# A change to a kernel

A Trainium2 kernel in Tile. Each change is traced through the code before it is run; then its result is given, and at the end why.

## The inputs

From the reference program:

~~~python
D_MODEL = 1024
BATCH = 1
SEQ = 256
DEPTH = 1
HG_HEADS = 8
HG_KEY_DIM = 128
HG_VAL_DIM = D_MODEL // HG_HEADS
HG_KEY = HG_HEADS * HG_KEY_DIM
HG_VAL = HG_HEADS * HG_VAL_DIM
HG_CHUNK = 64
SG_GROUPS = 8
SG_GROUP_DIM = 64
SG_WIDTH = SG_GROUPS * SG_GROUP_DIM
SG_CHUNK = 128
FFN_HIDDEN = ((8 * D_MODEL // 3 + 255) // 256) * 256
PLE_DIM = 256
EPS = 1e-6
IN_SPLITS = (HG_KEY, HG_KEY, HG_KEY, HG_VAL, HG_VAL, SG_WIDTH, SG_WIDTH, D_MODEL, D_MODEL)
N_IN = HG_KEY * 3 + HG_VAL * 2 + SG_WIDTH * 2 + D_MODEL * 2
HEAD_DIM_A = 64
N_HEADS_A = 8
WIDTH_A = N_HEADS_A * HEAD_DIM_A
DILATED_BRANCHES = ((128, 1), (512, 4), (2048, 16))
N_HEADS_B = 8
QK_NOPE_DIM = 64
QK_ROPE_DIM = 32
V_HEAD_DIM = 64
QK_HEAD_DIM_B = QK_NOPE_DIM + QK_ROPE_DIM
Q_LORA_RANK = 768
KV_LORA_RANK = 256
WIDTH_B = N_HEADS_B * V_HEAD_DIM
ROPE_THETA = 10000.0
MIX_WIDTH = WIDTH_A + WIDTH_B
D_FF = 4 * D_MODEL
REL_BUCKETS = 32
REL_MAX_DIST = 2048
Q_BLOCK = 128
IN_WIDTH = sum(IN_SPLITS_2)
def setup_inputs(seed=0):
    out = dict(first_inputs(seed))
    for name, value in second_inputs(seed + 1).items():
        if name != "x":
            out[name + "_2"] = value
    return out
def setup_inputs(seed=0):
    import zlib
    import numpy as np
    out = dict(_drawn_inputs(seed))
    spreads = {}
    factors = {'sg_ln_b': 5.306,
     'norm_mix_g_2': 5.322,
     'qnorm_a_g_2': 8.0,
     'knorm_a_g_2': 8.0,
     'cq_norm_g_2': 8.0,
     'ckv_norm_g_2': 8.0,
     'qnorm_b_g_2': 8.0,
     'knorm_b_g_2': 8.0,
     'norm_ffn_g_2': 5.669}
    for name, (base, spread) in spreads.items():
        noise = np.random.default_rng([zlib.crc32(name.encode()), seed]).standard_normal(out[name].shape)
        drawn = base * np.exp(spread * noise) if base else spread * noise
        out[name] = __import__('jax').numpy.asarray(drawn.astype(out[name].dtype))
    for name, factor in factors.items():
        out[name] = (out[name] * factor).astype(out[name].dtype)
    return out
~~~

## The kernel

This version passes the check below. Parts that the changes do not touch are left out, as marked.

~~~python
import math
from contextlib import ExitStack
import numpy as np
import concourse.bass as bass
import concourse.tile as tile
from concourse import mybir
from concourse._compat import with_exitstack
F32 = mybir.dt.float32
F32R = mybir.dt.float32r
BF16 = mybir.dt.bfloat16
I32 = mybir.dt.int32
U32 = mybir.dt.uint32
# ... lines 13 to 15 left out
PSUM = bass.MemoryType.PSUM
DRAM = bass.MemoryType.DRAM
P = 128
S = 256
NT = S // P
D = 1024
EPS = 1e-6
TINY = float(np.finfo(np.float32).tiny)
NEG = -1e30
# ... lines 25 to 27 left out
def cols(a, b, step=512, k0=0, k1=None):
    return [(c, min(step, b - c), k0, k1) for c in range(a, b, step)]
WEIGHTS = {
# ... lines 31 to 46 left out
    "w_uq_2": (768, cols(0, 768, 384)),
    "w_ukv_2": (256, cols(0, 1024)),
    "w_o_2": (1024, cols(0, 1024, 512, 4, 8) + cols(0, 1024, 512, 0, 4)),
# ... lines 50 to 52 left out
def units(name):
    k, blocks = WEIGHTS[name]
    out, off = {}, 0
    for c0, n, ka, kb in blocks:
        kb = kb or k // P
        for k0 in range(ka, kb, 1024 // n):
            nk = min(1024 // n, kb - k0)
            out.setdefault((c0, ka), []).append((off, k0, nk, n))
            off += P * nk * n
    return out
def packed(name, w):
    parts = []
    for (c0, _), pieces in units(name).items():
        for off, k0, nk, n in pieces:
            sub = w[k0 * P : (k0 + nk) * P, c0 : c0 + n].reshape(nk, P, n)
            parts.append(sub.transpose(1, 0, 2).reshape(-1))
    return np.concatenate(parts)
def t5_bucket(dist):
    dist = np.asarray(dist, dtype=np.int64)
    safe = np.maximum(dist, 1).astype(np.float32)
    large = 16 + (np.log(safe / 16) / math.log(2048 / 16) * 16).astype(np.int64)
    return np.where(dist < 16, dist, np.minimum(large, 31))
def constants():
    ident = np.eye(P, dtype=np.float32)
    flip = ident[::-1].copy()
    r = np.arange(P)
    masks = np.zeros((P, len(LEVELS), 64), np.uint32)
    for i, m in enumerate(LEVELS):
        a, b = r[:, None] % 64, r[None, :64]
        masks[:, i, :] = (a // (2 * m) == b // (2 * m)) & (a // m != b // m)
    inv = (1.0 / (np.float32(10000.0) ** (np.arange(0, 32, 2, dtype=np.float32) / np.float32(32)))).astype(np.float32)
    inv = np.broadcast_to(inv, (P, 16)).copy()
    d = 255 - np.arange(384)
    live = (d >= 0) & (d < S)
    mult = (d <= 128).astype(int) + ((d % 4 == 0) & (d <= 512)) + (d % 16 == 0)
    ok = live & (mult > 0)
    hot = np.zeros((33, 384), np.float32)
    b = t5_bucket(np.maximum(d, 0))
    hot[b[ok], np.nonzero(ok)[0]] = 1.0
    hot[32] = np.where(ok, np.log(np.maximum(mult, 1)), NEG).astype(np.float32)
    causal = np.where(r[None, :] <= r[:, None], 0.0, NEG).astype(np.float32)
    return {
        "c_f": np.concatenate([ident, flip, causal, inv], axis=1),
        "c_mask": masks.reshape(P, -1),
# ... lines 97 to 99 left out
def tile_kernel(ctx, tc, a, dbg=None):
    nc = tc.nc
    act = nc.scalar.activation
    ve = nc.vector
    def dump(name, ap):
        if dbg is not None and name in dbg:
            nc.gpsimd.dma_start(dbg[name], ap)
    const = ctx.enter_context(tc.tile_pool(name="const", bufs=1))
    wraw = ctx.enter_context(tc.tile_pool(name="wraw", bufs=5))
    whl = ctx.enter_context(tc.tile_pool(name="whl", bufs=5))
    small = ctx.enter_context(tc.tile_pool(name="small", bufs=2))
    slots = ctx.enter_context(tc.tile_pool(name="slots", bufs=12))
    psa = ctx.enter_context(tc.tile_pool(name="psa", bufs=5, space=PSUM))
    psm = ctx.enter_context(tc.tile_pool(name="psm", bufs=3, space=PSUM))
    uid = [0]
    def nm(s):
        uid[0] += 1
        return f"{s}_{uid[0]}"
    WOFF = 400
    def stream(name, c0, ka=0):
        out = []
        for off, k0, nk, n in units(name)[c0, ka]:
            w = nk * n
            with tc.high_priority(offset=WOFF):
                raw = wraw.tile([P, 1024], F32, tag="raw", name=nm("raw"))
                hi = whl.tile([P, 1024], F32R, tag="hi", name=nm("hi"))
                lo = whl.tile([P, 1024], F32R, tag="lo", name=nm("lo"))
                nc.sync.dma_start(raw[:, :w], a[name][off : off + P * w].rearrange("(p x) -> p x", p=P))
                split((hi[:, :w], lo[:, :w]), raw[:, :w])
            for i in range(nk):
                sl = slice(i * n, (i + 1) * n)
# ... lines 131 to 146 stand in the diff
        i0 = max(0, len(ws) - 8) if skew else len(ws)
        steps = [(i, t) for i in range(i0) for t in range(NT)]
        steps += [(i, t) for t in range(NT) for i in range(i0, len(ws))]
        for i, t in steps:
            kt, hi, lo, n = ws[i]
            st, sp = first and i == 0, last and i == len(ws) - 1
            xh, xl = (z[:, t * P : (t + 1) * P] for z in xT[kt])
            mm = nc.tensor.matmul(ps[t][:, :n], xh, hi, start=st, stop=False)
            if t and i == i0:
                tc.keep_in_program_order(mm)
            nc.tensor.matmul(ps[t][:, :n], xh, lo, start=False, stop=False)
            nc.tensor.matmul(ps[t][:, :n], xl, hi, start=False, stop=sp)
            if (t == NT - 1 or i >= i0) and i % 2:
                pump()
    def mm_feat(ws, xT, ps):
        n = ws[0][3]
        for i, (kt, hi, lo, _) in enumerate(ws):
            st, sp = i == 0, i == len(ws) - 1
            xh, xl = xT[kt]
            for m in range(n // P):
                o = ps[m // 2][:, (m % 2) * S : (m % 2 + 1) * S]
                sl = slice(m * P, (m + 1) * P)
# ... lines 169 to 173 left out
    def tok_block(name, c0, xT, skew=False):
        ps = [acc() for _ in range(NT)]
        mm_tok(stream(name, c0), xT, ps, skew)
        return ps
    def feat_block(name, c0, xT):
        n = units(name)[c0, 0][0][3]
        ps = [acc() for _ in range(n // 256)]
        mm_feat(stream(name, c0), xT, ps)
        return ps
    def slot(shape, dtype=F32, tag="b4"):
        return slots.tile(shape, dtype, tag=tag, name=nm("b"))
    def split(dst, src):
        return (
            act(dst[0], src, AF.Copy),
            ve.tensor_tensor(dst[1], src, dst[0].bitcast(F32), ALU.subtract),
        )
    def parts(kt, alloc=None):
        groups = []
        for k in range(0, kt, 4):
            n = min(4, kt - k)
            groups.append(tuple((alloc or slot)([P, n, S], F32R) for _ in range(2)))
        return groups, [tuple(z[:, k % 4] for z in groups[k // 4]) for k in range(kt)]
    def transpose_in(groups, src, t, g0, n):
        for i in range(0, n, 4):
            c = min(4, n - i)
            ps = psm.tile([P, 512], F32, tag="ms", name=nm("tp"))
            for j in range(c):
# ... lines 201 to 210 stand in the diff
        jk = small.tile([P, 1024], BF16, tag="jk", name=nm("jk"), bufs=1)
        act(jk[:, : x.shape[-1]], x, AF.Square, scale=float(width) ** -0.5, accum_out=ss)
    def rstd(pieces, width):
        ss = small.tile([P, 2], F32, tag="ss", name=nm("ss"), bufs=4)
        r = small.tile([P, 1], F32, tag="r1", name=nm("r"), bufs=6)
        sum_sq(pieces[0], width, ss[:, 0:1])
        nc.gpsimd.tensor_scalar(ss[:, 0:1], ss[:, 0:1], EPS, None, ALU.add)
        if len(pieces) == 2:
            sum_sq(pieces[1], width, ss[:, 1:2])
            nc.gpsimd.tensor_tensor(ss[:, 0:1], ss[:, 0:1], ss[:, 1:2], ALU.add)
        last[0] = nc.gpsimd.tensor_tensor(r, ss[:, 0:1], nhalf[:, 0:1], ALU.pow)
        return r
    def rows(*names):
        ns = [a[n].shape[0] for n in names]
        w = sum(ns)
        g = small.tile([P, 1024 if w > 256 else w], F32, tag="gb" if w > 256 else f"gb{w}", name=nm("g"))
        out, o = [], 0
        for name, n in zip(names, ns):
            with tc.high_priority(offset=900):
                nc.sync.dma_start(g[:, o : o + n], a[name].rearrange("(o n) -> o n", o=1).to_broadcast([P, n]))
            out.append(g[:, o : o + n])
            o += n
        return out if len(out) > 1 else out[0]
    HALF = [slice(j * 512, (j + 1) * 512) for j in range(2)]
    def crit():
        return tc.high_priority(offset=4000)
    def s512():
        return small.tile([P, 512], F32, tag="s512", name=nm("y"), bufs=3)
    def load_x():
        x = [slot([P, D]) for _ in range(NT)]
# ... lines 241 to 243 left out
    def scaled(x, r, g, t, groups):
        for j in range(2):
            y = s512()
            if r is None:
# ... lines 248 to 250 left out
            transpose_in(groups, y, t, j, 4)
    pre = ctx.enter_context(tc.tile_pool(name="pre", bufs=1))
    drp = ctx.enter_context(tc.tile_pool(name="drp", bufs=1, space=DRAM))
    plx = ctx.enter_context(ExitStack())
    plp = plx.enter_context(tc.tile_pool(name="plp", bufs=1))
    pw = [plp.tile([P, D], F32, name=f"pw{t}") for t in range(NT)]
    def ple_block(j):
        ps = tok_block("w_ple", 512 * j, pT)
        for t in range(NT):
            act(pw[t][:, HALF[j]], ps[t], AF.Copy)
    WOFF = 0
    with tc.high_priority(offset=10**6):
        x0 = load_x()
        g_row = small.tile([P, 1024], F32, tag="gb", name="g_row")[0:1]
        nc.scalar.dma_start(g_row, a["norm_mix_pre"].rearrange("(o n) -> o n", o=1))
        ident = const.tile([P, P], F32, name="ident")
        nc.scalar.dma_start(ident, a["c_f"][:, :P])
        praw = s512().rearrange("p (k s) -> p k s", k=2)
        nc.scalar.dma_start(praw, a["pT"].rearrange("(k p) s -> p k s", p=P))
        c_f = const.tile([P, 2 * P + 16], F32, name="c_f")
        nhalf = const.tile([P, 8], F32, name="nhalf")
        nc.gpsimd.memset(nhalf, -0.5)
        ones = const.tile([1, P], F32, name="ones")
        nc.gpsimd.memset(ones, 1.0)
        g0 = []
        for j in range(2):
            g0.append(acc())
            nc.tensor.matmul(g0[j], ones, g_row[:, HALF[j]], start=True, stop=True)
        hG, hT = parts(8)
        for t in range(NT):
            r = rstd([x0[t]], D)
            for j in range(2):
                y = s512()
                ve.scalar_tensor_tensor(y, x0[t][:, HALF[j]], r, g0[j], ALU.mult, ALU.mult)
                transpose_in(hG, y, t, j, 4)
        pG, pT = parts(2)
# ... lines 287 to 293 stand in the diff
    WOFF = 400
    flip = c_f[:, :P]
    causal = c_f[:, P : 2 * P]
    inv_freq = c_f[:, 2 * P :]
    lb = const.tile([P, 16], F32, name="lb")
    lb1 = const.tile([P, 16], F32, name="lb1")
    gam = fm[:, 0:16]
    mx = const.tile([P, 16], F32, name="mx")
    ve.tensor_tensor(mx, gam, gam, ALU.max)
    ve.tensor_tensor(mx, gam, mx, ALU.subtract)
    ex = const.tile([P, 16], F32, name="ex")
    act(ex, mx, AF.Exp)
    rx = const.tile([P, 16], F32, name="rx")
    ve.reciprocal(rx, ex)
    ve.tensor_tensor(ex, ex, rx, ALU.mult)
    ve.tensor_tensor(lb, ex, ex, ALU.subtract)
    ve.tensor_scalar(lb1, lb, -1.0, 1.0, ALU.mult, ALU.add)
    mix = ctx.enter_context(ExitStack())
    gla = mix.enter_context(tc.tile_pool(name="gla", bufs=2))
    def gla_inputs(grp):
        sets = []
        for i in range(2):
            sets.append((
                gla.tile([P, 4, 2, S], F32, tag="G", name=nm("G")),
                gla.tile([P, 2, 2, S], F32, tag="T0", name=nm("T0")),
                gla.tile([P, 2, S], F32, tag="q", name=nm("q")),
            ))
        ps = feat_block("w_in", grp * 512, hT)
        if grp == 0:
            ple_block(1)
        for i in range(2):
            q = sets[i][2]
            v = ps[i].rearrange("p (h s) -> p h s", h=2)
            sg = gla.tile([P, 2, S], F32, tag="sg", name=nm("sg"))
            act(sg, v, AF.Sigmoid)
            ve.tensor_tensor(q, v, sg, ALU.mult)
        for d in range(2):
            ps = feat_block("w_in", 1024 * (1 + d) + grp * 512, hT)
            for i in range(2):
                G, T0, q = sets[i]
                v = ps[i].rearrange("p (h s) -> p h s", h=2)
                sg = gla.tile([P, 2, S], F32, tag="sg", name=nm("sg"))
                act(T0[:, d], v, AF.Sigmoid)
                act(sg, v, AF.Sigmoid, scale=-1.0)
                for h in range(2):
                    c = d * 8 + grp * 4 + i * 2 + h
                    act(T0[:, d, h], T0[:, d, h], AF.Identity, scale=lb1[:, c : c + 1], bias=lb[:, c : c + 1])
                    act(G[:, 3 * d, h], sg[:, h], AF.Copy, scale=lb1[:, c : c + 1])
# ... lines 342 to 344 left out
    def mixed(G, arr, astep, h, start, m, size):
        base = G[:, arr, h, start : start + 1]
        dims = [list(base.ap[0]), [2 * m, size // (2 * m)], [astep * 2 * S + m, 2], [1, m]]
        return bass.AP(base.tensor, base.offset, dims)
    def at_blocks(AT, p0, p1, t0, n):
        base = AT[p0:p1, 0, 0, t0 : t0 + 1]
        return bass.AP(base.tensor, base.offset, [list(base.ap[0]), [2 * S + P, 2], [S, 2], [1, n]])
    def gla_scores(st3, AT):
        G, T, q = st3
        C = gla.tile([P, 4, 64], F32, tag="C", name=nm("C"))
        ks = gla.tile([P, 2, S], F32, tag="ks", name=nm("ks"), bufs=1)
        ve.tensor_tensor(ks, G[:, 0], G[:, 3], ALU.add)
        def scores(fn):
            ps = psm.tile([P, 4, 64], F32, tag="ms", name=nm("sc"))
# ... lines 359 to 367 left out
        def update(m):
            w = S // m
            for r in range(2):
# ... lines 371 to 374 left out
                dims, tdims = [list(base.ap[0]), [2 * S, 2]], [list(tb.ap[0]), [2 * w, 2]]
                if m == 64:
                    dims += [[S, 2], [1, m]]
# ... lines 378 to 385 left out
            Tn = gla.tile([P, 2, 2, w // 2], F32, tag=f"T{2 * m}", name=nm("T"), bufs=1)
# ... lines 387 to 391 left out
        ps = scores(lambda h, o, b: (at(ks, h, o, b), at(q, h, o, b)))
        act(C, ps, AF.Copy)
        yield
        for li, m in enumerate(LEVELS):
            kx = gla.tile([P, 2, S], F32, tag="kx", name=nm("kx"), bufs=2)
            act(kx.rearrange("p h (b r m) -> p (h b) r m", r=2, m=m), mixed(G, 0, 3, 0, 0, m, 2 * S), AF.Copy)
            ps = scores(lambda h, o, b: (at(kx, h, o, b), mixed(G, 1, 1, h, o + b, m, 64)))
            ve.copy_predicated(C, c_mask[:, li].unsqueeze(1).to_broadcast([P, 4, 64]), ps)
            T = update(m)
            yield
        ps = scores(lambda h, o, b: (G[:, 3 if b else 0, h, o + b : o + b + 64], G[:, 1 if b else 2, h, o + 64 - b : o + 128 - b]))
        for b in range(2):
            pr = slice(b * 64, (b + 1) * 64)
            act(at_blocks(AT, b * 64, b * 64 + 64, b * 64, 64), C[pr].rearrange("p (t h) x -> p t h x", t=2), AF.Copy)
            act(at_blocks(AT, b * 64, b * 64 + 64, 64 - b * 64, 64), ps[pr].rearrange("p (t h) x -> p t h x", t=2), AF.Copy)
        update(64)
        yield
        ps = psm.tile([P, 2, 2, P], F32, tag="ms", name=nm("sc"))
        for h in range(2):
            nc.tensor.matmul(ps[:, 0, h], G[:, 0, h, 0:P], G[:, 2, h, P:], start=True, stop=True)
# ... lines 412 to 422 stand in the diff
        for t in range(NT):
            po = psm.tile([P, 4, P], F32, tag="ms", name=nm("po"))
            for h in range(4):
                c = (grp * 4 + h) * P
                for s in range(NT):
                    nc.tensor.matmul(
                        po[:, h], ATs[h // 2][:, s, h % 2, t * P : (t + 1) * P], v_sb[s][:, c : c + P],
                        start=s == 0, stop=s == NT - 1,
                    )
            ss = small.tile([P, 4], F32, tag="sso", name=nm("ss"), bufs=2)
            for h in range(4):
                jk = small.tile([P, 1024], BF16, tag="jk", name=nm("jk"), bufs=1)
                act(jk[:, :P], po[:, h], AF.Square, scale=P ** -0.5, accum_out=ss[:, h : h + 1])
            r = power(ss, 4)
            for h in range(4):
                c = (grp * 4 + h) * P
                z = gz[t][:, c : c + P]
# ... lines 440 to 446 stand in the diff
        ps = tok_block("w_in", 3072 + 512 * j, hT)
        for t in range(NT):
            act(v_sb[t][:, HALF[j]], ps[t], AF.Copy)
    lng, lnb = rows("sg_ln_g", "sg_ln_b")
    swT = slot([P, 8, P])
    nc.gpsimd.dma_start(swT, a["sg_wT"].rearrange("p (g t) -> p g t", g=8))
    sv, u_sb = slot([P, NT, 512]), slot([P, NT, 512])
    ps = tok_block("w_in", 5632, hT)
    for t in range(NT):
        s0 = small.tile([P, 1], F32, tag="s0", name=nm("s0"))
        act(sv[:, t], ps[t], AF.Gelu, accum_out=s0)
        mu = small.tile([P, 1], F32, tag="mu", name=nm("mu"))
        nc.gpsimd.tensor_scalar(mu, s0, -1.0 / 512, None, ALU.mult)
        ve.tensor_scalar(sv[:, t], sv[:, t], mu, None, ALU.add)
        r = rstd([sv[:, t]], 512)
        ve.scalar_tensor_tensor(sv[:, t], sv[:, t], r, lng, ALU.mult, ALU.mult)
        ve.tensor_tensor(sv[:, t], sv[:, t], lnb, ALU.add)
    ps = tok_block("w_in", 5120, hT)
# ... lines 465 to 467 left out
    for gg in range(2):
        pg = psm.tile([P, 4, 2, 64], F32, tag="ms", name=nm("pg"))
        for g in range(4):
            gi = gg * 4 + g
            nc.tensor.matmul(pg[:, g], swT[:, gi], sv[:, :, gi * 64 : (gi + 1) * 64], start=True, stop=True)
        for g in range(4):
            gi = gg * 4 + g
            uu = u_sb[:, :, gi * 64 : (gi + 1) * 64]
            ve.scalar_tensor_tensor(uu, pg[:, g], fm[:, 16 + gi : 17 + gi], uu, ALU.add, ALU.mult)
# ... lines 477 to 479 left out
    sets1 = gla_inputs(1)
    hgn = rows("hg_norm")
    gz = [slot([P, D]) for _ in range(NT)]
    for j in range(2):
        ps = tok_block("w_in", 4096 + 512 * j, hT)
        for t in range(NT):
            z = gz[t][:, HALF[j]]
            sg = s512()
            act(sg, ps[t], AF.Sigmoid)
            ve.tensor_tensor(z, ps[t], sg, ALU.mult)
            ve.tensor_tensor(z, z, hgn[:, HALF[j]], ALU.mult)
        if j == 0:
# ... lines 492 to 498 stand in the diff
        for t in range(NT):
            act(m_b[t][:, HALF[j]], ps[t], AF.Sigmoid)
    for j in range(2):
        ps = tok_block("w_b", 512 * j, bT)
        for t in range(NT):
            z = m_b[t][:, HALF[j]]
            ve.tensor_tensor(z, ps[t], z, ALU.mult)
    sga = [slot([P, D]) for _ in range(NT)]
    for j in range(2):
        ps = tok_block("w_in", 6144 + 512 * j, hT)
        for t in range(NT):
            act(sga[t][:, HALF[j]], ps[t], AF.Sigmoid)
    drain()
    with crit():
        gla_out(AT1, 1)
# ... lines 514 to 521 left out
    for j in range(2):
        ps = tok_block("w_a", 512 * j, aT, skew=j == 1)
        with crit():
            for t in range(NT):
                z = sga[t][:, HALF[j]]
                ve.tensor_tensor(z, ps[t], z, ALU.mult)
                ve.tensor_tensor(z, z, m_b[t][:, HALF[j]], ALU.add)
                transpose_in(mG, z, t, j, 4)
    def residual_norm(xn, ps, x, g, t):
        r = rstd([ps[0][t], ps[1][t]], D)
        for j in range(2):
            z = xn[t][:, HALF[j]]
            ve.scalar_tensor_tensor(z, ps[j][t], r, g[:, HALF[j]], ALU.mult, ALU.mult)
            ve.tensor_tensor(z, z, x[t][:, HALF[j]], ALU.add)
    gpost = rows("norm_mix_post")
    ps = [tok_block("w_out", 512 * j, mT, skew=True) for j in range(2)]
    g2 = rows("norm_ffn_pre")
    x1 = [slot([P, D]) for _ in range(NT)]
    h2G, h2T = parts(8)
    with crit():
        for t in range(NT):
            residual_norm(x1, ps, x0, gpost, t)
# ... lines 544 to 550 stand in the diff
        nc.gpsimd.dma_start(pos_i, a["positions_2"].rearrange("(t p) -> p t", p=P))
        pos_f = pre.tile([P, NT], F32, name="pos_f")
        ve.tensor_copy(pos_f, pos_i)
        ang = pre.tile([P, NT, 16], F32, name="ang")
        for t in range(NT):
            ve.tensor_scalar(ang[:, t], inv_freq, pos_f[:, t : t + 1], None, ALU.mult)
        MAGIC = 12582912.0
        C1, C2 = 6.28125, 0.00193500518798828125
        C3 = 2.0 * math.pi - C1 - C2
        kk = pre.tile([P, NT, 16], F32, name="kk")
        ve.tensor_scalar(kk, ang, 1.0 / (2.0 * math.pi), MAGIC, ALU.mult, ALU.add)
        ve.tensor_scalar(kk, kk, -MAGIC, None, ALU.add)
        for c in (C1, C2, C3):
            ve.scalar_tensor_tensor(ang, kk, -c, ang, ALU.mult, ALU.add)
        PI = 3.1415925
        ve.tensor_scalar(kk, ang, math.pi / 2, None, ALU.is_gt)
        ve.tensor_scalar(trig[:, 0], ang, math.pi / 2, None, ALU.add)
        ve.scalar_tensor_tensor(trig[:, 0], kk, -2.0 * math.pi, trig[:, 0], ALU.mult, ALU.add)
# ... lines 569 to 574 stand in the diff
        nc.gpsimd.dma_start(rb[0:32], a["rel_bias_2"])
        hot = s512()[:33, :384]
        nc.gpsimd.dma_start(hot, a["c_hot"])
        yield
        pb = psm.tile([P, 512], F32, tag="ms", name="pb")
        nc.tensor.matmul(pb[:8, :384], rb, hot, start=True, stop=True)
        vec = s512()[:8, :384]
        act(vec, pb[:8, :384], AF.Copy)
        vd = drp.tile([8, 384], F32, name="vd")
        nc.gpsimd.dma_start(vd, vec)
        toe = [slot([P, 4, S]) for _ in range(2)]
        va = vd[:]
        for i in range(2):
            nc.gpsimd.dma_start(toe[i], bass.AP(va.tensor, va.offset + i * 4 * 384, [[1, P], [384, 4], [1, S]]))
        yield
        for i in range(4):
            pb = psm.tile([P, 512], F32, tag="ms", name=nm("pb"))
            nc.tensor.matmul(pb, flip, toe[i // 2][:, 2 * (i % 2) : 2 * (i % 2) + 2], start=True, stop=True)
            act(bias_a[:, 2 * i : 2 * i + 2], pb.rearrange("p (h s) -> p h s", h=2), AF.Copy)
    def hidden(pool, n_slots=0):
        left = [n_slots]
        def alloc(shape, dtype):
            left[0] -= 1
            return slot(shape, dtype) if left[0] >= 0 else pool.tile(shape, dtype, tag=nm("hid"), name=nm("hid"))
        return alloc
    ffx = ctx.enter_context(ExitStack())
    ffp = ffx.enter_context(tc.tile_pool(name="ffp", bufs=1))
    fft = ffx.enter_context(tc.tile_pool(name="fft", bufs=2))
    r2 = [rstd([x1[t]], D) for t in range(NT)]
    rep = ffp.tile([P, S], F32, name="rep")
    rep2 = rep.unsqueeze(1).to_broadcast([P, 2, S])
    hidG, hid = parts(FF1 // P, hidden(ffp))
    tabs = tables()
    for c0, n, _, _ in cols(0, FF1):
        if c0 == 0:
            pg = tok_block("w_gate", c0, h2T, skew=True)
            sgs = []
            for t in range(NT):
                sg, gt = fft.tile([P, 512], F32, tag="sg", name=nm("sg")), s512()
                act(sg, pg[t], AF.Sigmoid, scale=r2[t])
                act(gt, pg[t], AF.Copy, scale=r2[t])
                ve.tensor_tensor(sg, gt, sg, ALU.mult)
                sgs.append(sg)
            pu = tok_block("w_up", c0, h2T, skew=True)
# ... lines 619 to 621 left out
            for t in range(NT):
                pr = psm.tile([P, P], F32, tag="ms", name=nm("pr"))
                nc.tensor.matmul(pr, r2[t].to_broadcast([P, P]), ident, start=True, stop=True)
                act(rep[:, t * P : (t + 1) * P], pr, AF.Copy)
            continue
        if c0 >= 1024 and tabs is not None:
            with ExitStack() as es:
                for ins in (*marks, last[0]):
                    es.enter_context(tc.issue_after(ins.ins))
                next(tabs, None)
        pg = feat_block("w_gate", c0, h2T)
        sgs = []
        for i in range(n // 256):
# ... lines 635 to 639 left out
            sgs.append(sg.rearrange("p (k s) -> p k s", k=2))
# ... lines 641 to 646 left out
    gpost = rows("norm_ffn_post")
    ps = [tok_block("w_down", 512 * j, hid, skew=j == 1) for j in range(2)]
    x2 = [slot([P, D]) for _ in range(NT)]
# ... lines 650 to 656 left out
    gm2 = rows("norm_mix_g_2")
    x3 = [slot([P, D]) for _ in range(NT)]
    xG, xT = parts(8)
    ps = [tok_block("w_ple_gate", 512 * j, x2T, skew=True) for j in range(2)]
    with crit():
        for t in range(NT):
            for j in range(2):
                sg = s512()
                act(sg, ps[j][t], AF.Sigmoid)
                ve.tensor_tensor(sg, sg, pw[t][:, HALF[j]], ALU.mult)
                ve.tensor_tensor(x3[t][:, HALF[j]], sg, x2[t][:, HALF[j]], ALU.add)
            scaled(x3[t], None, gm2, t, xG)
    r3 = [rstd([x3[t]], D) for t in range(NT)]
    plx.close()
    atx = ctx.enter_context(ExitStack())
# ... lines 672 to 692 stand in the diff
            ve.scalar_tensor_tensor(ck, ck, r, gkv, ALU.mult, ALU.mult)
            transpose_in(cqG, cq, t, 0, 6)
            transpose_in(ckG, ck, t, 0, 2)
    def qkv_block(j):
        z = slot([P, NT, 512])
        ps = tok_block("w_in_2", 512 * j, xT)
# ... lines 699 to 742 stand in the diff
        nmx = small.tile([P, 8], F32, tag="nmx", name=nm("nmx"))
        den = small.tile([P, 8], F32, tag="den", name=nm("den"))
        rd = small.tile([P, 8], F32, tag="rd", name=nm("rd"))
        po = psm.tile([P, 4, P], F32, tag="ms", name=nm("po"))
        for h0 in range(0, 8, 2 * c):
            pair = [psm.tile([P, c, n], F32, tag="ms", name=nm("lg")) for _ in range(2)]
            for h in range(c):
# ... lines 750 to 833 stand in the diff
                ve.tensor_tensor(hx[t][:, HALF[j]], ps[j][t], x3[t][:, HALF[j]], ALU.add)
            scaled(hx[t], None, g3, t, h3G)
    atx.close()
    ffx = ctx.enter_context(ExitStack())
    ffp = ffx.enter_context(tc.tile_pool(name="ffq", bufs=1))
    fft = ffx.enter_context(tc.tile_pool(name="ffu", bufs=2))
    r4 = []
    for t in range(NT):
        r = rstd([hx[t]], D)
        rr = small.tile([P, 1], F32, tag="r1", name=nm("rr"), bufs=6)
        nc.gpsimd.tensor_tensor(rr, r, r, ALU.mult)
        r4.append(rr)
    hG, hid = parts(FF2 // P, hidden(ffp, 4))
    for c0, n, _, _ in cols(0, FF2):
        if c0 == 0:
            ps = tok_block("w_ff1_2", c0, h3T, skew=True)
# ... lines 850 to 855 left out
            continue
        ps = feat_block("w_ff1_2", c0, h3T)
# ... lines 858 to 862 left out
    for j in range(2):
        ps = tok_block("w_ff2_2", 512 * j, hid, skew=j == 1)
        for t in range(NT):
            y = s512()
            ve.scalar_tensor_tensor(y, ps[t], r4[t], hx[t][:, HALF[j]], ALU.mult, ALU.add)
            nc.scalar.dma_start(a["out"][t * P : (t + 1) * P, HALF[j]], y)
ROWS = (
    "norm_mix_pre", "hg_norm", "sg_ln_g", "sg_ln_b", "norm_mix_post", "norm_ffn_pre", "norm_ffn_post",
    "norm_mix_g_2", "qnorm_a_g_2", "knorm_a_g_2", "cq_norm_g_2", "ckv_norm_g_2", "qnorm_b_g_2",
    "knorm_b_g_2", "norm_ffn_g_2",
)
def laid_out(inputs):
    g = {k: np.asarray(v) for k, v in inputs.items()}
    out = {"x": g["x"].reshape(S, D), "pT": np.ascontiguousarray(g["p"].reshape(S, 256).T)}
    for name, (k, _) in WEIGHTS.items():
        out[name] = packed(name, g[name].reshape(k, -1))
# ... lines 879 to 884 stand in the diff
    out["rel_bias_2"] = g["rel_bias_2"]
    out.update(constants())
    return out
def kernel(**inputs):
    import concourse.bacc as _bacc
    from concourse.bass_utils import run_bass_kernel_spmd as _run
    nc = _bacc.Bacc("TRN2", target_bir_lowering=False, num_devices=1)
    arrays, args = {}, {}
    for name, v in laid_out(inputs).items():
        arrays[f"in_{name}_dram"] = v
        args[name] = nc.dram_tensor(f"in_{name}_dram", v.shape, mybir.dt.from_np(v.dtype), kind="ExternalInput").ap()
    args["out"] = nc.dram_tensor("out_0_dram", (S, D), F32, kind="ExternalOutput").ap()
# ... lines 897 to 899 left out
    return r.results[0]["out_0_dram"].reshape(1, S, D)
~~~

## The check

Each version is built for the chip and then run in the instruction-level simulator with its race detector on. The run must end, and the outputs must be finite and agree with the reference within bounds. A version can fail by a data race, a semaphore race, a deadlock, NaN or inf, wrong values, a read of memory that it has not written, or a refusal by the build. The simulator fills memory that was never written with NaN and refuses most reads of bytes that still belong to an earlier tile. Tile gives a tile its slot at its first write; tiles of one tag take their slots in the order in which the code first writes them, while other ready work may be reordered; a deadlock over slots is found when the kernel is built.

## Change 1, to the kernel above

~~~diff
--- before.py
+++ after.py
@@ -131,16 +131,19 @@
                 out.append((k0 + i, hi[:, sl], lo[:, sl], n))
         return out
     side, credit, last = [], [0.0, 1.0], [None, None]
+    def step():
+        if side:
+            g = side.pop(0)
+            if next(g, side) is not side:
+                side.append(g)
     def pump():
         credit[0] += credit[1]
         while credit[0] >= 1.0:
             credit[0] -= 1.0
-            if side and next(side[0], side) is side:
-                side.pop(0)
+            step()
     def drain():
         while side:
-            if next(side[0], side) is side:
-                side.pop(0)
+            step()
     def acc():
         return psa.tile([P, 512], F32, tag="acc", name=nm("acc"))
     def mm_tok(ws, xT, ps, skew=False, first=True, last=True):
@@ -201,10 +204,10 @@
                 nc.tensor.transpose(ps[:, j * P : (j + 1) * P], src[:, (i + j) * P : (i + j + 1) * P], ident)
             v = ps[:, : c * P].rearrange("p (k x) -> p k x", k=c)
             split([z[:, :, t * P : (t + 1) * P] for z in groups[g0 + i // 4]], v)
-    def power(ms, w):
+    def power(ms, w, eps=EPS, more=0.0):
         e = small.tile([P, w], F32, tag=f"e{w}", name=nm("e"), bufs=4)
         r = small.tile([P, w], F32, tag=f"r{w}", name=nm("r"), bufs=4)
-        nc.gpsimd.tensor_scalar(e, ms, EPS, None, ALU.add)
+        nc.gpsimd.tensor_scalar(e, ms, more, eps, ALU.add, ALU.add)
         nc.gpsimd.tensor_tensor(r, e, nhalf[:, :w], ALU.pow)
         return r
     def sum_sq(x, width, ss):
@@ -287,7 +290,7 @@
         split(pG[0], praw)
         ple_block(0)
         nc.sync.dma_start(c_f, a["c_f"][:, P:])
-        fm = const.tile([P, 24], F32, name="fm")
+        fm = const.tile([P, 28], F32, name="fm")
         nc.sync.dma_start(fm, a["fm"])
         c_mask = const.tile([P, len(LEVELS), 64], U32, name="c_mask")
         nc.sync.dma_start(c_mask, a["c_mask"].rearrange("p (l x) -> p l x", l=len(LEVELS)))
@@ -412,11 +415,6 @@
             nc.tensor.matmul(ps[:, 1, h], G[:, 3, h, P:], G[:, 1, h, 0:P], start=True, stop=True)
         base = AT[:, 0, 0, P : P + 1]
         act(bass.AP(base.tensor, base.offset, [list(base.ap[0]), [2 * S - P, 2], [S, 2], [1, P]]), ps, AF.Copy)
-    def both(a, b):
-        for _ in zip(a, b):
-            yield
-        for g in (a, b):
-            yield from g
     def gla_at():
         return gla.tile([P, 2, 2, S], F32, tag="AT", name=nm("AT"), bufs=3)
     def gla_out(ATs, grp):
@@ -440,7 +438,7 @@
                 ve.scalar_tensor_tensor(z, po[:, h], r[:, h : h + 1], z, ALU.mult, ALU.mult)
     sets0 = gla_inputs(0)
     AT0, AT1 = [gla_at() for _ in range(2)], []
-    side.append(both(*(gla_scores(s, A) for s, A in zip(sets0, AT0))))
+    side.extend(gla_scores(s, A) for s, A in zip(sets0, AT0))
     credit[:] = [0.0, 0.4]
     v_sb = [slot([P, D]) for _ in range(NT)]
     for j in range(2):
@@ -492,7 +490,7 @@
             drain()
             gla_out(AT0, 0)
             AT1 += [gla_at() for _ in range(2)]
-            side.append(both(*(gla_scores(s, A) for s, A in zip(sets1, AT1))))
+            side.extend(gla_scores(s, A) for s, A in zip(sets1, AT1))
     m_b = [slot([P, D]) for _ in range(NT)]
     for j in range(2):
         ps = tok_block("w_in", 7168 + 512 * j, hT)
@@ -544,7 +542,8 @@
             scaled(x1[t], None, g2, t, h2G)
     mix.close()
     trig = pre.tile([P, 2, NT, 16], F32, name="trig")
-    cos, sin = trig[:, 0], trig[:, 1]
+    rot_g = pre.tile([P, 2, 2, 2, NT, 16], F32, name="rot_g")
+    gain = pre.tile([P, 2], F32, name="gain")
     bias_a = pre.tile([P, 8, S], F32, name="bias_a")
     def tables():
         pos_i = pre.tile([P, NT], I32, name="pos_i")
@@ -569,6 +568,13 @@
         ve.tensor_copy(trig[:, 1], ang)
         ve.tensor_scalar(trig, trig, PI, -PI, ALU.min, ALU.max)
         act(trig, trig, AF.Sin)
+        for d, name in enumerate(("qnorm_b_g_2", "knorm_b_g_2")):
+            g = rows(name)
+            for i in range(2):
+                gi = g[:, 64 + 16 * i : 80 + 16 * i].unsqueeze(1).unsqueeze(1).to_broadcast([P, 2, NT, 16])
+                ve.tensor_tensor(rot_g[:, d, i], trig, gi, ALU.mult)
+        for i in range(2):
+            ve.tensor_tensor(gain[:, i : i + 1], fm[:, 24 + 2 * i : 25 + 2 * i], fm[:, 25 + 2 * i : 26 + 2 * i], ALU.mult)
         yield
         rb = pre.tile([33, 8], F32, name="rb")
         ve.memset(rb[32:33], 1.0)
@@ -672,21 +678,24 @@
     atp = atx.enter_context(tc.tile_pool(name="atp", bufs=1))
     att = atx.enter_context(tc.tile_pool(name="att", bufs=2))
     gq, gkv = rows("cq_norm_g_2"), rows("ckv_norm_g_2")
-    qg, kg, qga, kga = (rows(n) for n in ("qnorm_b_g_2", "knorm_b_g_2", "qnorm_a_g_2", "knorm_a_g_2"))
     def q8(shape, dtype):
         return att.tile(shape, dtype, tag="q8", name=nm("q8"), bufs=2)
-    cs = [atp.tile([P, 1056], F32, name=f"cs{t}") for t in range(NT)]
+    cs = att.tile([P, NT, 1024], F32, tag="L1", name="cs", bufs=1)
+    kr = atp.tile([P, NT, 32], F32, name="kr")
     for i in range(3):
         ps = tok_block("w_in_2", 1536 + 352 * i, xT, skew=i == 0)
         for t in range(NT):
-            act(cs[t][:, 352 * i : 352 * (i + 1)], ps[t][:, :352], AF.Copy, scale=r3[t])
+            n = 352 if i < 2 else 320
+            act(cs[:, t, 352 * i : 352 * i + n], ps[t][:, :n], AF.Copy, scale=r3[t])
+            if i == 2:
+                act(kr[:, t], ps[t][:, 320:352], AF.Copy, scale=r3[t])
     cq8 = [q8([P, 6, S], F32R) for _ in range(2)]
     cqG = [[z[:, 0:4] for z in cq8], [z[:, 4:6] for z in cq8]]
     cqT = [tuple(z[:, k] for z in cq8) for k in range(6)]
     ckG, ckT = parts(2, lambda sh, dt: atp.tile(sh, dt, tag=nm("ck"), name=nm("ck")))
     with crit():
         for t in range(NT):
-            cq, ck = cs[t][:, :768], cs[t][:, 768:1024]
+            cq, ck = cs[:, t, :768], cs[:, t, 768:]
             r = rstd([cq], 768)
             ve.scalar_tensor_tensor(cq, cq, r, gq, ALU.mult, ALU.mult)
             r = rstd([ck], 256)
@@ -699,44 +708,24 @@
         for t in range(NT):
             act(z[:, t], ps[t], AF.Copy, scale=r3[t])
         return z
-    qa = qkv_block(0)
-    qb = atp.tile([P, NT, 8, 96], F32, name="qb")
-    for j in range(2):
-        ps = tok_block("w_uq_2", 384 * j, cqT)
-        for t in range(NT):
-            act(qb[:, t, 4 * j : 4 * j + 4], ps[t][:, :384].rearrange("p (h d) -> p h d", h=4), AF.Copy)
-    kb = atp.tile([P, NT, 8, 96], F32, name="kb")
-    vb = slot([P, NT, 8, 64])
-    for j in range(2):
-        ps = tok_block("w_ukv_2", 512 * j, ckT)
-        for t in range(NT):
-            v = ps[t].rearrange("p (h x) -> p h x", h=4)
-            act(kb[:, t, 4 * j : 4 * j + 4, 0:64], v[:, :, 0:64], AF.Copy)
-            ve.tensor_copy(vb[:, t, 4 * j : 4 * j + 4], v[:, :, 64:])
-    def bc(ap, h, n):
+    def by_head(ap, h, n):
         return ap.unsqueeze(1).to_broadcast([P, h, n])
-    def head_sums(x, w, scale):
+    def head_rstd(x, w, eps, more=0.0, scale=1.0):
         sq = att.tile([P, 8, w], F32, tag="sq", name=nm("sq"), bufs=1)
         act(sq, x, AF.Square, scale=scale)
         ss = small.tile([P, 8], F32, tag="ss8", name=nm("ss"), bufs=4)
         ve.tensor_reduce(ss, sq, axis=AX.X, op=ALU.add)
-        return ss
-    def rope(dst, src, t, h):
-        c, s = bc(cos[:, t], h, 16), bc(sin[:, t], h, 16)
-        t1 = att.tile([P, h, 16], F32, tag=f"t1{h}", name=nm("t1"), bufs=1)
-        t2 = att.tile([P, h, 16], F32, tag=f"t2{h}", name=nm("t2"), bufs=1)
-        a1, a2 = src[:, :, 0:16], src[:, :, 16:32]
-        ve.tensor_tensor(t1, a1, s, ALU.mult)
-        ve.tensor_tensor(t2, a2, s, ALU.mult)
-        ve.tensor_tensor(dst[:, :, 0:16], a1, c, ALU.mult)
-        ve.tensor_tensor(dst[:, :, 16:32], a2, c, ALU.mult)
-        ve.tensor_tensor(dst[:, :, 0:16], dst[:, :, 0:16], t2, ALU.subtract)
-        ve.tensor_tensor(dst[:, :, 16:32], dst[:, :, 16:32], t1, ALU.add)
-    def scale_heads(x, r, g, w):
-        ve.tensor_tensor(x, x, r.unsqueeze(2).to_broadcast([P, 8, w]), ALU.mult)
-        if g is not None:
-            ve.tensor_tensor(x, x, bc(g, 8, w), ALU.mult)
-    def attend(logits_of, v, bias, t, groups, g0):
+        return power(ss, 8, eps, more)
+    def rotate(x, d, t, h):
+        tmp = att.tile([P, 4, h, 16], F32, tag=f"rot{h}", name=nm("rot"), bufs=1)
+        for i in range(2):
+            for c in range(2):
+                ve.tensor_tensor(
+                    tmp[:, 2 * i + c], x[:, :, 16 * i : 16 * i + 16], by_head(rot_g[:, d, i, c, t], h, 16), ALU.mult
+                )
+        ve.tensor_tensor(x[:, :, :16], tmp[:, 0], tmp[:, 3], ALU.subtract)
+        ve.tensor_tensor(x[:, :, 16:], tmp[:, 2], tmp[:, 1], ALU.add)
+    def attend(logits_of, v, t, rq, bias, groups, g0):
         n = (t + 1) * P
         L = att.tile([P, 8, n], F32, tag=f"L{t}", name=nm("L"), bufs=1)
         c = 4 // (t + 1)
@@ -750,84 +739,126 @@
                 for e in range(2):
                     logits_of(h0 + 2 * h + e, t, pair[e][:, h])
             for e in range(2):
-                bias(L, pair[e], slice(h0 + e, h0 + 2 * c, 2), c, t)
+                hs = slice(h0 + e, h0 + 2 * c, 2)
+                if bias is None:
+                    ve.tensor_tensor(L[:, hs, t * P :], pair[e][:, :, t * P :], by_head(causal, c, P), ALU.add)
+                    if t:
+                        act(L[:, hs, :P], pair[e][:, :, :P], AF.Copy)
+                    continue
+                for h in range(c):
+                    i = h0 + 2 * h + e
+                    ve.scalar_tensor_tensor(
+                        L[:, i], pair[e][:, h], rq[:, i : i + 1], bias[:, i, (1 - t) * P :], ALU.mult, ALU.add
+                    )
+            if h0 % 4 == 2 or c == 4:
+                yield
         for h0 in range(0, 8, 4):
             hs = slice(h0, h0 + 4)
             ve.tensor_reduce(nmx[:, hs], L[:, hs], axis=AX.X, op=ALU.max)
-            ve.tensor_scalar(nmx[:, hs], nmx[:, hs], -1.0, None, ALU.mult)
+            if bias is None:
+                ve.scalar_tensor_tensor(nmx[:, hs], nmx[:, hs], -1.0, rq[:, hs], ALU.mult, ALU.mult)
+            else:
+                ve.tensor_scalar(nmx[:, hs], nmx[:, hs], -1.0, None, ALU.mult)
             for h in range(h0, h0 + 4):
-                act(L[:, h], L[:, h], AF.Exp, bias=nmx[:, h : h + 1], accum_out=den[:, h : h + 1])
+                sc = rq[:, h : h + 1] if bias is None else 1.0
+                act(L[:, h], L[:, h], AF.Exp, bias=nmx[:, h : h + 1], scale=sc, accum_out=den[:, h : h + 1])
             ve.reciprocal(rd[:, hs], den[:, hs])
             for h in range(h0, h0 + 4):
                 ve.tensor_scalar(L[:, h], L[:, h], rd[:, h : h + 1], None, ALU.mult)
+            yield
             PT = att.tile([P, t + 1, 4, P], F32, tag="PT", name=nm("PT"), bufs=2)
             for s in range(t + 1):
                 pp = psm.tile([P, 4, P], F32, tag="ms", name=nm("pp"))
                 for h in range(4):
                     nc.tensor.transpose(pp[:, h], L[:, h0 + h, s * P : (s + 1) * P], ident)
                 act(PT[:, s], pp, AF.Copy)
+            yield
             for h in range(h0, h0 + 4):
                 e = (h % 2) * 64
                 o = po[e : e + 64, h // 2]
                 for s in range(t + 1):
                     nc.tensor.matmul(o, v(s, h), PT[:, s, h - h0], start=s == 0, stop=s == t, tile_position=(0, e))
         split([z[:, :, t * P : (t + 1) * P] for z in groups[g0]], po)
+        yield
+    qa = qkv_block(0)
+    qb = atp.tile([P, NT, 8, 96], F32, name="qb")
+    for j in range(2):
+        ps = tok_block("w_uq_2", 384 * j, cqT)
+        for t in range(NT):
+            act(qb[:, t, 4 * j : 4 * j + 4], ps[t][:, :384].rearrange("p (h d) -> p h d", h=4), AF.Copy)
+    kb = atp.tile([P, NT, 8, 96], F32, name="kb")
+    vb = slot([P, NT, 8, 64])
+    for j in range(2):
+        ps = tok_block("w_ukv_2", 512 * j, ckT)
+        for t in range(NT):
+            v = ps[t].rearrange("p (h x) -> p h x", h=4)
+            act(kb[:, t, 4 * j : 4 * j + 4, 0:64], v[:, :, 0:64], AF.Copy)
+            act(vb[:, t, 4 * j : 4 * j + 4], v[:, :, 64:], AF.Copy)
     oG, oT = parts(8)
     qbT, kbT = q8([96, 8, S], F32), q8([96, 8, S], F32)
-    for t in range(NT):
-        r = power(head_sums(qb[:, t], 96, 96 ** -0.5), 8)
-        scale_heads(qb[:, t], r, qg, 96)
-        rot = att.tile([P, 8, 32], F32, tag="rot", name=nm("rot"), bufs=1)
-        rope(rot, qb[:, t, :, 64:], t, 8)
-        ve.tensor_copy(qb[:, t, :, 64:], rot)
-        ve.tensor_copy(kb[:, t, :, 64:], bc(cs[t][:, 1024:], 8, 32))
-        r = power(head_sums(kb[:, t], 96, 96 ** -0.5), 8)
-        scale_heads(kb[:, t], r, kg, 96)
-        rot = att.tile([P, 8, 32], F32, tag="rot", name=nm("rot"), bufs=1)
-        rope(rot, kb[:, t, :, 64:], t, 8)
-        ve.tensor_copy(kb[:, t, :, 64:], rot)
-        for z, zT in ((qb, qbT), (kb, kbT)):
-            for h4 in range(2):
-                ps = psm.tile([P, 4, P], F32, tag="ms", name=nm("tp"))
-                for h in range(4):
-                    nc.tensor.transpose(ps[:96, h], z[:, t, h4 * 4 + h, :], ident)
-                act(zT[:, h4 * 4 : h4 * 4 + 4, t * P : (t + 1) * P], ps[:96], AF.Copy)
-    def logits_b(h, t, o):
-        nc.tensor.matmul(o, qbT[:, h, t * P : (t + 1) * P], kbT[:, h, : (t + 1) * P], start=True, stop=True)
-    def bias_of_b(L, ps, h, c, t):
-        sc = 1.0 / math.sqrt(96)
-        ve.scalar_tensor_tensor(L[:, h, t * P :], ps[:, :, t * P :], sc, bc(causal, c, P), ALU.mult, ALU.add)
-        if t:
-            act(L[:, h, :P], ps[:, :, :P], AF.Copy, scale=sc)
-    for t in range(NT):
-        attend(logits_b, lambda s, h: vb[:, s, h], bias_of_b, t, oG, 1)
+    def latent():
+        rqs = []
+        for t in range(NT):
+            rqs.append(head_rstd(qb[:, t], 96, 96 * EPS))
+            rotate(qb[:, t, :, 64:], 0, t, 8)
+            yield
+            sr = small.tile([P, 1], F32, tag="sr", name=nm("sr"))
+            sum_sq(kr[:, t], 96, sr)
+            rk = head_rstd(kb[:, t, :, :64], 64, EPS, sr, 96 ** -0.5)
+            rotate(kr[:, t : t + 1], 1, t, 1)
+            rb = rk.unsqueeze(2)
+            ve.tensor_tensor(kb[:, t, :, 64:], by_head(kr[:, t], 8, 32), rb.to_broadcast([P, 8, 32]), ALU.mult)
+            ve.tensor_tensor(kb[:, t, :, :64], kb[:, t, :, :64], rb.to_broadcast([P, 8, 64]), ALU.mult)
+            yield
+            for z, zT, sc in ((qb, qbT, 1.0), (kb, kbT, gain[:96, 1:2])):
+                for h4 in range(2):
+                    ps = psm.tile([P, 4, P], F32, tag="ms", name=nm("tp"))
+                    for h in range(4):
+                        nc.tensor.transpose(ps[:96, h], z[:, t, h4 * 4 + h, :], ident)
+                    act(zT[:, h4 * 4 : h4 * 4 + 4, t * P : (t + 1) * P], ps[:96], AF.Copy, scale=sc)
+                yield
+        def logits(h, t, o):
+            nc.tensor.matmul(o, qbT[:, h, t * P : (t + 1) * P], kbT[:, h, : (t + 1) * P], start=True, stop=True)
+        for t in range(NT):
+            yield from attend(logits, lambda s, h: vb[:, s, h], t, rqs[t], None, oG, 1)
+    qaT, kaT = atp.tile([P, 4, S], F32, name="qaT"), atp.tile([P, 4, S], F32, name="kaT")
+    def to_feat(z, zT, t, sc):
+        ps = psm.tile([P, 4, P], F32, tag="ms", name=nm("tp"))
+        for k in range(4):
+            nc.tensor.transpose(ps[:, k], z[:, t, k * P : (k + 1) * P], ident)
+        act(zT[:, :, t * P : (t + 1) * P], ps, AF.Copy, scale=sc)
+    def dilated_q():
+        for t in range(NT):
+            to_feat(qa, qaT, t, 1.0)
+            rqa.append(head_rstd(qa[:, t].rearrange("p (h d) -> p h d", h=8), 64, 64 * EPS))
+            yield
+    def dilated():
+        for t in range(NT):
+            x = ka[:, t].rearrange("p (h d) -> p h d", h=8)
+            r = head_rstd(x, 64, EPS, 0.0, 0.125)
+            ve.tensor_tensor(x, x, r.unsqueeze(2).to_broadcast([P, 8, 64]), ALU.mult)
+            to_feat(ka, kaT, t, gain[:, 0:1])
+            yield
+        def logits(h, t, o):
+            r = slice((h % 2) * 64, (h % 2) * 64 + 64)
+            nc.tensor.matmul(o, qaT[r, h // 2, t * P : (t + 1) * P], kaT[r, h // 2, : (t + 1) * P], start=True, stop=True)
+        for t in range(NT):
+            yield from attend(logits, lambda s, h: va[:, s, h * 64 : (h + 1) * 64], t, rqa[t], bias_a, oG, 0)
+    rqa = []
+    credit[:] = [0.0, 2.0]
+    side.extend([latent(), dilated_q()])
     ka = qkv_block(1)
-    qaT, kaT = slot([P, 4, S]), slot([P, 4, S])
-    for t in range(NT):
-        for z, g, zT in ((qa, qga, qaT), (ka, kga, kaT)):
-            x = z[:, t].rearrange("p (h d) -> p h d", h=8)
-            r = power(head_sums(x, 64, 0.125), 8)
-            scale_heads(x, r, g, 64)
-            ps = psm.tile([P, 4, P], F32, tag="ms", name=nm("tp"))
-            for k in range(4):
-                nc.tensor.transpose(ps[:, k], z[:, t, k * P : (k + 1) * P], ident)
-            act(zT[:, :, t * P : (t + 1) * P], ps, AF.Copy)
-    def logits_a(h, t, o):
-        r = slice((h % 2) * 64, (h % 2) * 64 + 64)
-        nc.tensor.matmul(o, qaT[r, h // 2, t * P : (t + 1) * P], kaT[r, h // 2, : (t + 1) * P], start=True, stop=True)
-    def bias_of_a(L, ps, h, c, t):
-        ve.scalar_tensor_tensor(L[:, h], ps, 0.125, bias_a[:, h, (1 - t) * P :], ALU.mult, ALU.add)
-    va_ = qkv_block(2)
-    for t in range(NT):
-        attend(logits_a, lambda s, h: va_[:, s, h * 64 : (h + 1) * 64], bias_of_a, t, oG, 0)
+    va = qkv_block(2)
+    side.append(dilated())
     ps = [[acc() for _ in range(NT)] for _ in range(2)]
     for j in range(2):
         mm_tok(stream("w_o_2", 512 * j, 4), oT, ps[j], last=False)
+    drain()
     g3 = rows("norm_ffn_g_2")
     hx = [slot([P, D]) for _ in range(NT)]
     h3G, h3T = parts(8)
     for j in range(2):
-        mm_tok(stream("w_o_2", 512 * j, 0), oT, ps[j], skew=True, first=False)
+        mm_tok(stream("w_o_2", 512 * j, 0), oT, ps[j], skew=j == 1, first=False)
     with crit():
         for t in range(NT):
             for j in range(2):
@@ -879,6 +910,9 @@
     for name in ROWS:
         out[name] = g[name].reshape(-1)
     fm = [g["lb_gamma_fwd"].reshape(8, P).T, g["lb_gamma_bwd"].reshape(8, P).T, g["sg_b"].reshape(8, P).T]
+    for name, n in (("qnorm_a_g_2", 64), ("knorm_a_g_2", 64), ("qnorm_b_g_2", 64), ("knorm_b_g_2", 64)):
+        v = g[name].reshape(-1)[:n]
+        fm.append(np.concatenate([v, v if "_a_" in name else np.ones(P - n, v.dtype)]).reshape(P, 1))
     out["fm"] = np.ascontiguousarray(np.concatenate(fm, axis=1))
     out["sg_wT"] = np.ascontiguousarray(g["sg_w"].reshape(8, P, P).transpose(2, 0, 1)).reshape(P, -1)
     out["positions_2"] = g["positions_2"].reshape(-1)
~~~

### Trace

1. The hunks in order.
   - `step()` rotates `side` round robin; `pump` and `drain` use it.
   - `power` gains `eps` and `more`; it keeps tags `e{w}`, `r{w}` with `bufs=4`.
   - `fm` grows from 24 to 28 columns.
   - `both` is removed; `side.extend(...)` replaces it twice.
   - `rot_g`, `gain` join pool `pre`; `tables()` fills them.
   - `cs` moves to tag `L1`; `kr` is new; `qg, kg, qga, kga` go.
   - `head_rstd`, `rotate` replace `head_sums`, `rope`, `scale_heads`; `attend` becomes a generator taking `rq`.
   - `latent`, `dilated_q`, `dilated` are run from `side`, with `credit[:] = [0.0, 2.0]`; `drain()` follows the first half of `w_o_2`.
   - `laid_out` appends four columns to `fm`.

2. Round robin for the gated scores. `both` ran a, b, a, b through `zip`; `side.extend` with pop and append runs a, b, a, b too, one per credit instead of two. Does a dropped generator lose work? `next(g, side) is not side` re-appends a live one, and `drain` loops until `side` is empty, so nothing is lost. With half the rate, more score steps fall after `gla_inputs(1)`, whose `G` tiles (`bufs=2`) wait for the sets0 reads. The score steps use `ms`, `C`, `ks`, `kx`, `T*`, `AT` and none of these waits on a sets1 tile, so the printed lines show no cycle there.

3. `power` operands. `nc.gpsimd.tensor_scalar(e, ms, more, eps, ALU.add, ALU.add)` takes an immediate or `sr` [P,1] in SBUF, and all operands are SBUF, so the Pool engine's lack of PSUM access does not bite. With defaults it computes ms + 0 + EPS, as before.

4. `fm` columns. 8+8+8 then four of 128x1 gives 28. The `_a_` columns are v twice (64+64); the `_b_` columns are v[:64] and 64 ones. `gain[:, 0:1]` = col 24 × col 25, `gain[:, 1:2]` = col 26 × col 27. For `kaT`, partition p of block k holds dim p mod 64, which matches. For `kbT`, rows 64 to 95 get 1, as the rotary gain sits in `rot_g`.

5. `rotate`. `rot_g[:, d, i]` is trig × gain half i. tmp0 = x1g1cos, tmp1 = x1g1sin, tmp2 = x2g2cos, tmp3 = x2g2sin; outputs tmp0−tmp3 and tmp2+tmp1 are the rotation. `x` is written only after the four products read it, and Tile orders those accesses. The algebra holds.

6. Norm scales. `head_rstd(qb[:, t], 96, 96 * EPS)` yields rstd/√96, so the attention scale is folded in. For k, `sr` is sum(kr²)/96 taken before rotation, added as `more`. In the latent branch Exp uses scale rq and bias −max·rq; the mask value −1e30 stays hugely negative after a positive rq. Values look right.

7. `cs` in tag `L1`, `bufs=1`: 2×1024×4 = 8192 bytes, equal to L at t=1 (8×256×4). Its readers, the `cqG` and `ckG` transposes, come before the t=1 attend, so its slot returns. Space: `cs` leaves atp (8448 bytes); `qaT` and `kaT` enter (8192) with `kr` (256). Growth elsewhere is about 1 to 2 KiB, and the total cannot be formed.

8. PSUM tag `ms`, 3 slots. Can two `po` and a pair coexist? `po` is first written at the PV matmuls and held over two yields. A generator writing its pair holds no `po` of its own, so the peak there is 1 + 2 = 3. With two `po` held, `pp` needs one at a time: 3. That count closes, provided each `ms` tile in code order can be written in turn.

9. Tag `r8`. Before, each `r` was consumed at once by `scale_heads`. Now `rqs` and `rqa` keep theirs until `attend`. Is four slots enough? `ka = qkv_block(1)` is not skewed, so it pumps at t=1, i = 1, 3, 5, 7, two steps each: L1, D1, L2, D2, L3, D3 (end), L4, L5. First writes of `r8`:
   - L1 `rqs.append(head_rstd(qb[:, t], 96, 96 * EPS))`: rq0.
   - D1 `rqa.append(head_rstd(...))`: rqa0.
   - L2 `rk = head_rstd(kb[:, t, :, :64], ...)`: rk0.
   - D2: rqa1.
   - L5: rq1.
   - L6, in `qkv_block(2)`: rk1.

10. Lifetimes. rk0 has its last readers in L2, the two `rb.to_broadcast` multiplies, so its slot goes to rq1. Then rq0, rqa0, rqa1 and rq1 fill all four slots. rk1 needs a fifth. Who releases one? rq0's readers are in `attend` at t=0: the nmx `scalar_tensor_tensor` and `sc = rq[:, h : h + 1]` in Exp. rqa0 and rqa1 are read only by `dilated`'s attend, rq1 by the latent attend at t=1.

11. Can attend t=0 run ahead of rk1 by reordering? Its data need only columns 0 to 127 of `qbT` and `kbT`, already filled by L3 and L4. But its logits go to `pair = [psm.tile([P, c, n], F32, tag="ms", ...)]`, and the `ms` tiles are first written in code order. Before them in that order stand the L7 and L8 tiles for t=1: `nc.tensor.transpose(ps[:96, h], z[:, t, h4 * 4 + h, :], ident)`, in L8 with z = `kb`. Those in L8 read `kb[:, 1]`, which the two multiplies by rk1 write.

12. The loop is therefore closed: rk1's slot waits for rq0's release; that waits for the t=0 Exp; that needs L from the t=0 pair; that pair's `ms` slot comes after the t=1 `kb` transposes; those wait for rk1. The dilated branch offers no exit: its attend also takes `ms` tiles later, and `dilated()` is appended only after `va`. If slots were taken as a ring, rq1 would already wait on rq0 and the same loop would form through the t=1 `qb` transposes.

13. Other transient tags: `e8` and `ss8` have four slots and are consumed at once; `sr` is two deep and read in its own step. `ATs` and `qa`, `ka` tiles show no further hold. No unordered access appears among the printed lines, since Tile sets the waits.

14. Forecast: the values are right on paper, but five simultaneously needed `r8` tiles meet four slots, with the only release sitting behind `ms` tiles that need the fifth. This follows from code order alone and not from timing, so the build should find a deadlock over slots before any run.

Verdict before the run: it deadlocks (chance of passing: 5 in 100).

### Result

The version deadlocked.

~~~text
DeadlockException: Deadlock detected!
Tile r_1109_5974 (needed by I-5976, InstTensorTensor from kernel.py::211) is waiting for a slot of tag 'r8' of pool 'small' (bufs=4); all of that tag's slots are held by r_1061_5792, r_1067_5813, r_1079_5859, r_1087_5915.
Tile hi_1207_6513 (needed by I-6516, InstActivation from kernel.py::190) is waiting for a slot of tag 'hi' of pool 'whl' (bufs=5); all of that tag's slots are held by hi_1134_6116, hi_1156_6218, hi_1159_6224, hi_1201_6477, hi_1204_6483.
Tile raw_1267_6648 (needed by I-6651, InstDMACopy from kernel.py::127) is waiting for a slot of tag 'raw' of pool 'wraw' (bufs=5); all of that tag's slots are held by raw_1206_6512, raw_1209_6518, raw_1258_6630, raw_1261_6636, raw_1264_6642.
If the tiles on a line above must be live at the same time, raise bufs= for their tag or give some of them another tag.
  line 931, in kernel: with tile.TileContext(nc) as tc:
~~~

## Trying a fix

Steps 9 to 12 found it: r_1109 is rk1; r_1061, r_1067, r_1079, r_1087 are rq0, rqa0, rqa1, rq1. Tag `r8` needs five slots. Also, `w_o_2` reads `oT[4]` to `oT[7]` before latent, 13 of 19 yields traced, first writes them; latent must be drained first.

~~~diff
--- before.py
+++ after.py
@@ -207,5 +207,5 @@
     def power(ms, w, eps=EPS, more=0.0):
         e = small.tile([P, w], F32, tag=f"e{w}", name=nm("e"), bufs=4)
-        r = small.tile([P, w], F32, tag=f"r{w}", name=nm("r"), bufs=4)
+        r = small.tile([P, w], F32, tag=f"r{w}", name=nm("r"), bufs=5)
         nc.gpsimd.tensor_scalar(e, ms, more, eps, ALU.add, ALU.add)
         nc.gpsimd.tensor_tensor(r, e, nhalf[:, :w], ALU.pow)
@@ -850,4 +850,5 @@
     ka = qkv_block(1)
     va = qkv_block(2)
+    drain()
     side.append(dilated())
     ps = [[acc() for _ in range(NT)] for _ in range(2)]
~~~

Four held scales and one transient rk fill five `r8` slots; rk1 can take rk0's, and the later key scales follow rk1. The new `drain()` completes `oG[1]` before the first half of `w_o_2` reads it, while `dilated` still runs beside that half. The extra slots cost 32 bytes for `r8` and 16 for `r4` per partition before padding. A slot limit later on, or the unformed space total, remains the risk; both look small. Chance of passing: 84 in 100.

The patched version passed the check.

The run confirms that the two edits together pass the check; neither was tested alone, and the patched version was not run on a chip. The patch cures the fault. It gives up interleaving `dilated` with the last six yields of `latent`. "reads `oT[4]` to `oT[7]` before latent" goes slightly too far: `latent` resumes after i = 1, so the t=0 halves of `oT[6]` and `oT[7]` were written first.

## Why change 1 failed

A slot is released after its last reader, while tiles of one tag are first written in code order. Before the change `scale_heads` read each `r` at once, and every `attend` was traced in full before the `w_o_2` matmuls.

The `oT` fault, which no run showed and which is read from the code, has its own rule: a read traced before the first write gets no wait on that write. In change 1 the `drain()` after the first half of `w_o_2` came too late for `latent`.

On a chip. The build stops while the instructions are being ordered, so no program exists and nothing reaches a chip.

The trace in hindsight. The forecast of a deadlock was right, and steps 9 to 12 decided it. The message also settles step 12's doubt "If slots were taken as a ring": rq1 does hold a slot. That clause also names the wrong link: the t=1 `qb` transposes read nothing that rq1 scales, since only `attend` reads `rqs`, so a ring would have closed through rk1 and the `kb` transposes as well.

Step 14, "the values are right on paper", is false. `latent` gets 5 steps in `ka` and 8 in `va`, 13 in all; the t=0 `split` into `oG[1]` is in its 14th. `mm_tok(stream("w_o_2", 512 * j, 4), oT, ps[j], last=False)` therefore reads `oT[4]` before any write to it in code order. The trace never checked this. Step 13's "since Tile sets the waits" does not reach this read, because no wait is set on a write that is traced later. Step 2 leaned partly on left-out lines.

To carry over. When work moves into interleaved generators, list the first writes of each tag in pumped order and count against `bufs` the tiles held until a later stage, together with those that must be written before that stage can release one. Count also the steps done before each consumer, to see that its operands are already written.
